# The channel-mean and channel-variance path of branch A's layer norm: vector-engine pre-summing of the four channel tiles, its buffers, semaphores and schedule

A Trainium2 kernel in raw Bass, reviewed for correctness before it was run.

## The reference

~~~python
import jax, jax.numpy as jnp
from jax import lax
import numpy as np
D_MODEL = 1024
BATCH = 1
SEQ = 1024
DEPTH = 1
A_W = D_MODEL // 2
CONV_A = 31
B_W = D_MODEL // 2
CONV_B = 3
C_HEADS = 8
C_HEAD_DIM = 64
C_W = C_HEADS * C_HEAD_DIM
Q_BLOCK = 128
M_HEADS = 4
M_HEAD_DIM = 64
M_W = M_HEADS * M_HEAD_DIM
MEM_LEN = 256
N_BRANCH = 4
ALPHA = (2.0 * DEPTH) ** 0.25
BETA = (8.0 * DEPTH) ** -0.25
LN_EPS = 1e-5
SPLITS = (
    2 * A_W, A_W,
    B_W, B_W, B_W, B_W,
    C_W, C_W, C_W, C_HEADS, C_W,
    M_W, M_W,
    N_BRANCH * D_MODEL,
)
IN_COLS = sum(SPLITS)
SPLIT_CUTS = tuple(int(c) for c in np.cumsum(SPLITS)[:-1])
kernel_name = 'hybrid_gated_conformer_shortconv_fox_memxattn'
def _layer_norm(x, g, b):
    xf = x.astype(jnp.float32)
    mu = jnp.mean(xf, axis=-1, keepdims=True)
    var = jnp.mean(jnp.square(xf - mu), axis=-1, keepdims=True)
    y = ((xf - mu) * lax.rsqrt(var + LN_EPS)).astype(x.dtype)
    return y * g + b
def _causal_dwconv(x, w):
    k_width, ch = w.shape
    return lax.conv_general_dilated(
        x, w[:, None, :].astype(x.dtype), window_strides=(1,),
        padding=[(k_width - 1, 0)],
        dimension_numbers=('NWC', 'WIO', 'NWC'),
        feature_group_count=ch)
def _forgetting_attention(q, k, v, logf):
    bsz, seq, heads, dh = q.shape
    scale = dh ** -0.5
    cum = jnp.cumsum(logf, axis=1).transpose(0, 2, 1)
    outs = []
    for i in range(seq // Q_BLOCK):
        q0, end = i * Q_BLOCK, (i + 1) * Q_BLOCK
        s = jnp.einsum('bqhd,bkhd->bhqk', q[:, q0:end], k[:, :end]).astype(jnp.float32) * scale
        decay = cum[:, :, q0:end, None] - cum[:, :, None, :end]
        q_pos = q0 + jnp.arange(Q_BLOCK)
        k_pos = jnp.arange(end)
        causal = q_pos[:, None] >= k_pos[None, :]
        s = jnp.where(causal, s + decay, -jnp.inf)
        p = jax.nn.softmax(s, axis=-1).astype(v.dtype)
        outs.append(jnp.einsum('bhqk,bkhd->bqhd', p, v[:, :end]))
    return jnp.concatenate(outs, axis=1)
def _cross_attention(q, k, v):
    dh = q.shape[-1]
    s = jnp.einsum('bshd,bmhd->bhsm', q, k).astype(jnp.float32) * (dh ** -0.5)
    p = jax.nn.softmax(s, axis=-1).astype(v.dtype)
    return jnp.einsum('bhsm,bmhd->bshd', p, v)
def setup_inputs(seed: int = 0) -> dict:
    key = jax.random.key(seed)
    ks = jax.random.split(key, 20)
    f32 = jnp.float32
    nrm = lambda k, shape, scale: jax.random.normal(k, shape, f32) * scale
    return {
        'x': nrm(ks[0], (BATCH, SEQ, D_MODEL), 1.0),
        'mem': nrm(ks[1], (BATCH, MEM_LEN, D_MODEL), 1.0),
        'w_in': nrm(ks[2], (DEPTH, D_MODEL, IN_COLS), D_MODEL ** -0.5),
        'b_forget': jax.random.uniform(ks[3], (DEPTH, C_HEADS), f32, 1.0, 5.0),
        'conv_a_w': nrm(ks[4], (DEPTH, CONV_A, A_W), CONV_A ** -0.5),
        'conv_a_b': nrm(ks[5], (DEPTH, A_W), 0.02),
        'ln_a_g': 1.0 + nrm(ks[6], (DEPTH, A_W), 0.05),
        'ln_a_b': nrm(ks[7], (DEPTH, A_W), 0.02),
        'conv_b_w': nrm(ks[8], (DEPTH, CONV_B, B_W), CONV_B ** -0.5),
        'w_kv_mem': nrm(ks[9], (DEPTH, D_MODEL, 2 * M_W), D_MODEL ** -0.5),
        'mem_ln_g': 1.0 + nrm(ks[10], (D_MODEL,), 0.05),
        'mem_ln_b': nrm(ks[11], (D_MODEL,), 0.02),
        'p_a': nrm(ks[12], (DEPTH, A_W, D_MODEL), BETA * A_W ** -0.5),
        'p_b': nrm(ks[13], (DEPTH, B_W, D_MODEL), BETA * B_W ** -0.5),
        'p_c': nrm(ks[14], (DEPTH, C_W, D_MODEL), BETA * C_W ** -0.5),
        'p_m': nrm(ks[15], (DEPTH, M_W, D_MODEL), BETA * M_W ** -0.5),
        'w_out': nrm(ks[16], (DEPTH, D_MODEL, D_MODEL), BETA * D_MODEL ** -0.5),
        'ln_g': 1.0 + nrm(ks[17], (DEPTH, D_MODEL), 0.05),
        'ln_b': nrm(ks[18], (DEPTH, D_MODEL), 0.02),
    }
def reference(x, mem, w_in, b_forget, conv_a_w, conv_a_b, ln_a_g, ln_a_b, conv_b_w,
              w_kv_mem, mem_ln_g, mem_ln_b, p_a, p_b, p_c, p_m, w_out, ln_g, ln_b):
    bsz, seq, _ = x.shape
    mem_n = _layer_norm(mem, mem_ln_g, mem_ln_b)
    for l in range(DEPTH):
        proj = x @ w_in[l]
        (a_glu, a_gate, b_h, b_b, b_c, b_gate, c_q, c_k, c_v, c_f, c_gate,
         m_q, m_gate, g) = jnp.split(proj, SPLIT_CUTS, axis=-1)
        a_u, a_v = jnp.split(a_glu, 2, axis=-1)
        a = _causal_dwconv(a_u * jax.nn.sigmoid(a_v), conv_a_w[l]) + conv_a_b[l]
        a = jax.nn.silu(_layer_norm(a, ln_a_g[l], ln_a_b[l]))
        y_a = (a * jax.nn.silu(a_gate)) @ p_a[l]
        hb = b_b * _causal_dwconv(b_c * b_h, conv_b_w[l])
        y_b = (hb * jax.nn.silu(b_gate)) @ p_b[l]
        q = c_q.reshape(bsz, seq, C_HEADS, C_HEAD_DIM)
        k = c_k.reshape(bsz, seq, C_HEADS, C_HEAD_DIM)
        v = c_v.reshape(bsz, seq, C_HEADS, C_HEAD_DIM)
        logf = jax.nn.log_sigmoid((c_f + b_forget[l]).astype(jnp.float32))
        o_c = _forgetting_attention(q, k, v, logf).reshape(bsz, seq, C_W)
        y_c = (o_c * jax.nn.silu(c_gate)) @ p_c[l]
        mk, mv = jnp.split(mem_n @ w_kv_mem[l], 2, axis=-1)
        o_m = _cross_attention(
            m_q.reshape(bsz, seq, M_HEADS, M_HEAD_DIM),
            mk.reshape(bsz, MEM_LEN, M_HEADS, M_HEAD_DIM),
            mv.reshape(bsz, MEM_LEN, M_HEADS, M_HEAD_DIM)).reshape(bsz, seq, M_W)
        y_m = (o_m * jax.nn.silu(m_gate)) @ p_m[l]
        gates = jax.nn.sigmoid(g.reshape(bsz, seq, N_BRANCH, D_MODEL))
        merged = (gates[:, :, 0] * y_a + gates[:, :, 1] * y_b
                  + gates[:, :, 2] * y_c + gates[:, :, 3] * y_m)
        out = merged @ w_out[l]
        x = _layer_norm(ALPHA * x + out, ln_g[l], ln_b[l])
    return x
_drawn_inputs = setup_inputs
def setup_inputs(seed=0):
    import zlib
    import numpy as np
    out = dict(_drawn_inputs(seed))
    spreads = {}
    factors = {'mem': 5.878,
     'b_forget': 188.16,
     'conv_a_b': 64.0,
     'ln_a_g': 200.0,
     'ln_a_b': 200.0,
     'w_kv_mem': 5.636,
     'mem_ln_g': 8.0,
     'mem_ln_b': 22.44,
     'p_m': 5.514,
     'ln_b': 2.909,
     'conv_a_w': 2.865,
     'conv_b_w': 8.0,
     'p_b': 8.0,
     'p_c': 64.0}
    for name, (base, spread) in spreads.items():
        noise = np.random.default_rng([zlib.crc32(name.encode()), seed]).standard_normal(out[name].shape)
        drawn = base * np.exp(spread * noise) if base else spread * noise
        out[name] = __import__('jax').numpy.asarray(drawn.astype(out[name].dtype))
    for name, factor in factors.items():
        out[name] = (out[name] * factor).astype(out[name].dtype)
    return out
~~~

## The kernel before

This version passed the check below.

Parts that the change does not touch are left out, as marked.

~~~python
from contextlib import ExitStack
import concourse.bass as bass
from concourse import mybir
F32 = mybir.dt.float32
F32R = mybir.dt.float32r
ACT = mybir.ActivationFunctionType
ALU = mybir.AluOpType
AX = mybir.AxisListType
P = 128
BIG = 1.0e30
def hybrid_mixer(nc, xT, x, mem, w_in, b_forget, conv_a_wT, conv_a_b, ln_a_g, ln_a_b, conv_b_wT,
                 w_kv_mem, mem_ln_g, mem_ln_b, p_a, p_b, p_c, p_m, w_out, ln_g, ln_b, out):
    D, T = xT.shape
    KT = D // P
    HALF = T // 2
    NT = T // P
    DT = D // P
    CONV_A, A_W = conv_a_wT.shape[1], conv_a_wT.shape[0]
    CONV_B, B_W = conv_b_wT.shape[1], conv_b_wT.shape[0]
    PAD_A, PAD_B = CONV_A - 1, CONV_B - 1
    HEADS = b_forget.shape[0]
    DH = 64
    C_W = HEADS * DH
    MEM = mem.shape[0]
    MT = MEM // P
    M_W = w_kv_mem.shape[1] // 2
    M_HEADS = M_W // DH
    CT = A_W // P
    MP = M_W // P
    QSCALE = DH ** -0.5
    ALPHA = 2.0 ** 0.25
    EPS = 1e-5
# ... lines 33 to 41 left out
    PAIRS = ([("a_v", 0), ("a_u", 0), ("a_v", 1), ("a_u", 1)]
             + [(name, i) for i in range(2) for name in ("b_c", "b_h", "b_gate", "b_b")]
             + [("g", i) for i in range(4 * DT // 2)] + [("a_gate", 0), ("a_gate", 1)])
    NP = len(PAIRS)
    G0 = 12
    AG0 = NP - 2
    ORDER = (1, 5, 6, 2, 7, 3, 4)
    SEQ = [(u, p) for u in range(2, NP) for p in ORDER]
    NQ = len(SEQ)
    SLOT_OF = {up: j for j, up in enumerate(SEQ)}
    RING = 5
    COPY_NO, SUM_NO, TANH_NO = {}, {}, {}
# ... lines 54 to 60 left out
    S_ADDS = [(u, s) for u in range(2, NP) for s in (1, 3, 2, 4)]
    S_NO = {us: n + 1 for n, us in enumerate(S_ADDS)}
    GATE_PAIRS = [u for u in range(NP) if PAIRS[u][0] == "g"]
    S_C = 3
    S_M = S_C + 4 * CT
    S_P = S_M + 1
    BR_A, BR_B, BR_C, BR_M = 0, 1, 2, 3
    P_TILES = ([(BR_A, dt) for dt in range(DT)] + [(BR_B, dt) for dt in range(DT)] + [(BR_C, 0), (BR_C, 1)]
               + [(BR_M, dt) for dt in range(DT)] + [(BR_C, dt) for dt in range(2, DT)])
    S_END = S_P + len(P_TILES)
    TILE = {S_P + n: bd for n, bd in enumerate(P_TILES)}
    S_OF = {bd: s for s, bd in TILE.items()}
    IN_M = 2 * DT
# ... lines 74 to 80 left out
    CONV_OPS = 2 * (CONV_A - 1)
    assert at == CONV_OPS * CT
    ADD_NO, ADDM_NO = {}, {}
# ... lines 84 to 88 left out
    BASE = (nc.sbuf_base + 63) // 64 * 64
    KB = 1024
    def at_(name, shape, dt, off):
        return nc.alloc_sbuf_tensor_at(name, shape, dt, offset=BASE + off)
    KH = KT // 2
# ... lines 94 to 103 left out
    slot = [at_(f"slot{i}", [P, 2, T], F32, o * KB) for i, o in enumerate((108, 116, 16, 48))]
    t_hi = [at_(f"t{i + 1}_hi", [P, KH, HALF], F32R, (124 + 16 * i) * KB) for i in range(4)]
    t_lo = [at_(f"t{i + 1}_lo", [P, KH, HALF], F32R, (132 + 16 * i) * KB) for i in range(4)]
    WA = PAD_A + T
    glu = at_("glu", [P, CT, WA], F32, 188 * KB)
    r11 = at_("r11", [P, KH, HALF], F32, 132 * KB)
    r12 = at_("r12", [P, KH, HALF], F32, 164 * KB)
    r21 = at_("r21", [P, KH, HALF], F32, 180 * KB)
    r22 = at_("r22", [P, KH, HALF], F32, 172 * KB)
    t2_raw = at_("t2_raw", [P, KH, HALF], F32, 148 * KB)
    first_hi = [at_(f"first_hi{i}", [P, KH, P], F32R, (82 + 2 * i) * KB) for i in range(3)]
    first_lo = [at_(f"first_lo{i}", [P, KH, P], F32R, (116 + 2 * i) * KB) for i in range(3)]
    ln_hi = [at_(f"ln_hi{i}", [P, T], F32R, (16, 48)[i] * KB) for i in range(2)]
    ln_lo = [at_(f"ln_lo{i}", [P, T], F32R, (20, 52)[i] * KB) for i in range(2)]
    ln_sq = [at_(f"ln_sq{i}", [P, T], F32, (20, 52)[i] * KB) for i in range(2)]
    w_raw = at_("w_raw", [P, 2, KT, P], F32, 64 * KB)
    w_hi = at_("w_hi", [P, 2, KT, P], F32R, 72 * KB)
    w_lo = at_("w_lo", [P, 2, KT, P], F32R, 80 * KB)
    z_raw = at_("z_raw", [P, CT, T], F32, 88 * KB)
    z_lo = at_("z_lo", [P, CT, T], F32R, 88 * KB)
    z_hi = at_("z_hi", [P, CT, T], F32R, 128 * KB)
    wkv = at_("wkv", [P, KT, 2 * M_W], F32, 124 * KB)
    memT = at_("memT", [P, KT, MEM], F32, 140 * KB)
    mem_sb = at_("mem_sb", [P, MT, D], F32, 148 * KB)
    wf_stack = at_("wf_stack", [P, KT, P], F32R, 156 * KB)
    negcum = at_("negcum", [HEADS, T], F32, 160 * KB)
    f_z = at_("f_z", [HEADS, T], F32, 164 * KB)
# ... lines 131 to 216 left out
    cum_dram = nc.dram_tensor("cum_scratch", [HEADS, T], F32, kind="Internal").ap()
    g_dram = nc.dram_tensor("gate_scratch", [4 * DT, P, T], F32, kind="Internal").ap()
    z_dram = nc.dram_tensor("z_scratch", [2 * CT, P, T], F32, kind="Internal").ap()
    ctx = ExitStack()
    with ctx:
        pj = ctx.enter_context(nc.psum_tensor("pj", [P, 4, HALF], F32))
        pt = ctx.enter_context(nc.psum_tensor("pt", [P, 2, HALF], F32))
        po = ctx.enter_context(nc.psum_tensor("po", [P, 2, HALF], F32))
# ... lines 225 to 232 left out
        def sem(name):
            return ctx.enter_context(nc.semaphore(name))
# ... lines 235 to 254 left out
        s_pad = sem("glu_padded")
        s_conv0 = sem("conv_first_taps")
        s_conv = sem("conv_steps")
        s_cwa = sem("conv_weights_scaled")
        s_bp = sem("b_product_made")
        s_b0 = sem("b_first_tap")
        s_bt = sem("b_taps")
        s_sg = sem("pair_silu_made")
        s_bz = sem("b_gated")
        s_zs = sem("z_made")
        s_zst = sem("z_stored")
        s_gst = [sem(f"gates_stored{i}") for i in range(2)]
        s_lmh = sem("ln_operand_hi_made")
        s_lml = sem("ln_operand_lo_made")
        s_lmm = sem("ln_mean_steps")
        s_lvm = sem("ln_var_steps")
        s_sd = sem("ln_std")
        s_rs = sem("ln_rstd")
        s_lnc = sem("ln_centred")
        s_sq = sem("ln_squared")
        s_an = sem("a_scaled")
        s_ag = sem("a_affine")
        s_at = sem("a_tanh")
        s_as = sem("a_silu_made")
        s_x12 = sem("x_block_12_loaded_again")
# ... lines 280 to 351 left out
        F_STEPS = 9
        STK_HEAD = 3
        STK_PAIR = 2 * STK_HEAD
        X_M = 2 * CT + 2
        UNITS = 2 * NT
# ... lines 357 to 360 left out
        TB_HEAD = sum(len(batches(i)) for i in range(NT))
        TB_PAIR = 2 + 2 * TB_HEAD
        def tb_before(u):
            return 2 + (u // NT) * TB_HEAD + sum(len(batches(i)) for i in range(u % NT))
        PV_PAIR = 2 * (NT // 2)
        assert TB_PAIR % 2 == 0
        M_FILL = [(S_M, h, k, KT) for h in range(2) for k in range(KT)]
        M_FILL += [(s, h, k, CT) for s in range(S_P, S_P + IN_M) for h in range(2) for k in range(CT)]
        PER = len(M_FILL) // (2 * NT)
        assert PER * 2 * NT == len(M_FILL)
        M_ENDS, P_ENDS, M_SPLITS = {}, {}, {0: [S_M + 1]}
# ... lines 372 to 567 left out
        def _(pe):
# ... lines 569 to 610 left out
                    dst = bank_x(u)
                pe.wait_ge(s_rlo, j + 1)
                if u == 2 and p in (5, 6, 7, 4):
                    pe.wait_ge(s_xbl, {5: 6, 6: 7, 7: 8, 4: 9}[p])
                for k in range(KH):
                    hi, lo = x_block(p, k)
                    w_h, w_l = ring_hi[:, j % RING, k, :], ring_lo[:, j % RING, k, :]
                    nc.tensor.matmul(dst, w_h, hi, start=k == 0 and p in (1, 2, 5), stop=False, skip_group_check=True)
                    nc.tensor.matmul(dst, w_h, lo, start=False, stop=False, skip_group_check=True)
                    mm = nc.tensor.matmul(dst, w_l, hi, start=False, stop=k == KH - 1,
                                          skip_group_check=True)
                mm.then_inc(s_prod, 1)
            def channel_step(ct, done):
                for h in range(2):
                    for r in (ln_hi[ct % 2], ln_lo[ct % 2]):
                        mm = nc.tensor.matmul(po[:, h, :], ones_ln[:, :], r[:, h * HALF:(h + 1) * HALF],
                                              start=ct == 0 and r is ln_hi[0], stop=ct == CT - 1 and r is ln_lo[1])
                mm.then_inc(done, 1)
            for g in range(8):
                u, n, h = g // 2 % 2, g % 2, g // 4
                for k in range(KT):
                    e = 4 * u + 2 * n + k // KH
                    if h == 0 and k % KH == 0:
                        pe.wait_ge(s_elo, e + 1)
                    if g == 0 and k in (0, 2, KH):
                        pe.wait_ge(s_xbl, k // 2 + 1)
                    if g == 4 and k % KH == 0:
                        pe.wait_ge(s_xbl, 4 + k // KH)
                    w_h, w_l = first_w(e)
                    nc.tensor.matmul(bank(g), w_h[:, k % KH, :], xT_hi[:, h, k, :], start=k == 0, stop=False)
                    nc.tensor.matmul(bank(g), w_h[:, k % KH, :], xT_lo[:, h, k, :], start=False, stop=False)
                    mm = nc.tensor.matmul(bank(g), w_l[:, k % KH, :], xT_hi[:, h, k, :], start=False, stop=k == KT - 1)
                mm.then_inc(s_grp, 1)
            for j in range(NQ):
                for ct, (u, i) in enumerate(((AG0 - 4, 3), (AG0 - 4, 4), (AG0 - 3, 0), (AG0 - 3, 1))):
                    if here(j, u, i):
                        if ct == 0:
                            pe.wait_ge(s_cst, 3)
                        pe.wait_ge(s_lml, ct + 1)
                        channel_step(ct, s_lmm)
                for ct, (u, i) in enumerate(((AG0 - 2, 1), (AG0 - 2, 2), (AG0 - 1, 0), (AG0 - 1, 1))):
                    if here(j, u, i):
                        if ct == 0:
                            pe.wait_ge(s_lnc, CT)
                        pe.wait_ge(s_lml, CT + ct + 1)
                        channel_step(ct, s_lvm)
                product(j)
            def hs(h):
                return slice(h * HALF, (h + 1) * HALF)
            def k_steps(s, j, h, k0, k1, bank, nk=KT):
                for k in range(k0, k1):
                    for e, piece in enumerate(pieces(nk)):
                        if h == 0 and k == piece.start:
                            pe.wait_ge(s_wlo, 2 * s + 1 + e)
                    hi, lo = xT_hi[:, h, k, :], xT_lo[:, h, k, :]
                    nc.tensor.matmul(pj[:, bank, :], w_hi[:, j % 2, k, :], hi, start=k == 0, stop=False)
                    nc.tensor.matmul(pj[:, bank, :], w_hi[:, j % 2, k, :], lo, start=False, stop=False)
                    mm = nc.tensor.matmul(pj[:, bank, :], w_lo[:, j % 2, k, :], hi, start=False, stop=k == nk - 1)
# ... lines 669 to 725 left out
            def scores(c, u):
# ... lines 727 to 731 left out
                L = max(i + 1, 2) * P
# ... lines 733 to 824 left out
            TB, PV, UN = TB_PAIR * CT, PV_PAIR * CT, UNITS * CT
# ... lines 826 to 911 left out
        SUM_IN = {5: 1, 6: 2, 7: 3, 3: 4}
# ... lines 913 to 915 left out
        def _(act):
            def x_hi(n, dst, src):
                nc.scalar.activation(dst, src, ACT.Copy).then_inc(s_xbh, 1)
            def w_hi_make(j):
                u, p = SEQ[j]
# ... lines 921 to 926 left out
                else:
                    act.wait_ge(s_wp[u % 2], w_count(u))
                nc.scalar.activation(ring_hi[:, j % RING, :, :], w_src(u, p), ACT.Copy).then_inc(s_rhi, 1)
            def copy(u, p):
                act.wait_ge(s_prod, SLOT_OF[u, p] + 1)
                if u > 2:
                    act.wait_ge(s_sum, SUM_NO[u - 1, {1: 2, 5: 7, 6: 3}[p]])
                dst, src = {1: (cp1, bank_x(u)), 5: (cp5, bank_z(u)), 6: (cp6, bank_x(u))}[p]
                nc.scalar.activation(dst[:, :], src, ACT.Copy).then_inc(s_copy, 1)
            def homes(u):
                name = PAIRS[u][0]
# ... lines 938 to 941 left out
            def tanh_first(u):
# ... lines 943 to 945 left out
                if u == 10:
                    act.wait_ge(s_zst, 32)
                if u == AG0:
                    act.wait_ge(s_an, CT)
                if u == AG0 + 1:
                    act.wait_ge(s_zst, 16 * (CT + 2))
                act.wait_ge(s_sum, SUM_NO[u, 7])
                nc.scalar.activation(dst[:, 1, HALF:T], src[:, 1, HALF:T], ACT.Tanh, scale=0.5).then_inc(s_tanh, 1)
# ... lines 954 to 959 left out
                    op.then_inc(s_xfree[u % 2], 1)
                nc.scalar.activation(dst[:, 0, :], src[:, 0, :], ACT.Tanh, scale=0.5).then_inc(s_tanh, 1)
            def conv_first(ct):
                act.wait_ge(s_cwa, 1)
                act.wait_ge(s_pad, CT)
                act.wait_ge(s_glu, 6)
                act.wait_ge(s_xfree[1], 1)
                if ct:
                    act.wait_ge(s_conv, CONV_OPS * ct)
                for h in range(2):
                    nc.scalar.activation(po[:, h, :], glu[:, ct, h * HALF:(h + 1) * HALF], ACT.Identity,
                                         scale=cwa[:, ct, 0:1], bias=cab[:, ct:ct + 1]).then_inc(s_conv0, 1)
            def mean_hi(ct):
                act.wait_ge(s_conv, CONV_OPS * CT)
                if ct >= 2:
                    act.wait_ge(s_lmm, ct - 1)
                else:
                    act.wait_ge(s_zst, 64)
                nc.scalar.activation(ln_hi[ct % 2][:, :], glu[:, ct, PAD_A:WA], ACT.Copy).then_inc(s_lmh, 1)
            def square_hi(ct):
                act.wait_ge(s_lnc, ct + 1)
                if ct >= 2:
                    act.wait_ge(s_lvm, ct - 1)
                nc.scalar.activation(ln_sq[ct % 2][:, :], glu[:, ct, PAD_A:WA], ACT.Square).then_inc(s_sq, 1)
                act.wait_ge(s_sq, ct + 1)
                nc.scalar.activation(ln_hi[ct % 2][:, :], ln_sq[ct % 2][:, :], ACT.Copy).then_inc(s_lmh, 1)
            def affine(ct):
                act.wait_ge(s_an, ct + 1)
                nc.scalar.activation(glu[:, ct, PAD_A:WA], glu[:, ct, PAD_A:WA], ACT.Identity,
                                     scale=lag[:, ct:ct + 1], bias=lab[:, ct:ct + 1]).then_inc(s_ag, 1)
            def a_tanh(ct):
                act.wait_ge(s_ag, ct + 1)
                if ct >= 2:
                    act.wait_ge(s_as, ct - 1)
                nc.scalar.activation(slot[3][:, ct % 2, :], glu[:, ct, PAD_A:WA], ACT.Tanh, scale=0.5).then_inc(s_at, 1)
            def split_w(sh, j, nk=KT, free=True):
                act.wait_ge(s_wld[j % 2], raw_count(sh, j))
                if free:
                    act.wait_ge(s_pj, 4 * sh + 2 * j - 2)
                for k in pieces(nk):
                    nc.scalar.activation(w_hi[:, j % 2, k, :], w_raw[:, j % 2, k, :], ACT.Copy).then_inc(s_whi, 1)
            def first_hi_make(e):
                if e < 4:
                    act.wait_ge(s_wp0[("11", "12", "2", "2")[e]], 16)
                else:
                    act.wait_ge(s_wp1[e // 2 % 2], 16)
                nc.scalar.activation(first_w(e)[0], first_src(e), ACT.Copy).then_inc(s_ehi, 1)
            def first_tanh(g):
                act.wait_ge(s_grp, g + 1)
# ... lines 1009 to 1043 left out
            for u in range(2, NP):
                name, pair_i = PAIRS[u]
                for i, p in enumerate(ORDER):
# ... lines 1047 to 1049 left out
                    if j + RING < NQ:
                        w_hi_make(j + RING)
                    if i == 0:
                        if PAIRS[u - 1][0] == "b_h":
                            for n in range(2):
                                act.wait_ge(s_bp, 2 * (PAIRS[u - 1][1] + 1))
                                act.wait_ge(s_xfree[1], (u - 1) // 2)
                                ct = 2 * PAIRS[u - 1][1] + n
                                nc.scalar.activation(slot[1][:, n, :], slot[0][:, n, :], ACT.Identity,
                                                     scale=cwb[:, ct, 2:3]).then_inc(s_b0, 1)
                    if i == 1 and u in (4, 12, 16, 20):
                        conv_first((u - 8) // 4 if u > 4 else 0)
                    if u == AG0 - 4 and i in (0, 4):
                        for ct in range(i // 2, i // 2 + 2):
                            mean_hi(ct)
                    if (u, i) in ((AG0 - 3, 3), (AG0 - 3, 4), (AG0 - 2, 2), (AG0 - 2, 3)):
                        square_hi(2 * (u - AG0 + 3) + i - (3, 2)[u - AG0 + 3])
                    if (u, i) == (AG0 - 1, 2):
                        act.wait_ge(s_lvm, CT)
                        act.wait_ge(s_fix, 1)
                        for h in range(2):
                            op = nc.scalar.activation(slot[2][:, 0, h * HALF:(h + 1) * HALF], po[:, h, :], ACT.Sqrt,
                                                      bias=eps[:, 0:1])
                        op.then_inc(s_sd, 1)
                    if u == AG0 and i < CT:
                        affine(i)
                        a_tanh(i)
                    if (u, i) == (AG0 + 1, 2):
                        act.wait_ge(s_rlo, NQ)
                        split_w(0, 0, free=False)
                    if (u, i) == (AG0 + 1, 5):
                        act.wait_ge(s_x12, 16)
                        act.wait_ge(s_sg, 2 * 2 + 2)
                        act.wait_ge(s_xfree[0], NP // 2 - 1)
                        nc.scalar.activation(xT_hi[:, 1, 0:KH, :], x12_raw[:, :, :], ACT.Copy).then_inc(s_x12h, 1)
                    if p == 3 and (u, p) in TANH_NO:
                        tanh_first(u)
                    if p == 4 and (u, p) in TANH_NO:
                        tanh_rest(u)
                    if p == 4 and name == "b_c":
                        act.wait_ge(s_prod, j + 1)
                        act.wait_ge(s_sum, SUM_NO[u, 3])
                        nc.scalar.activation(slot[0][:, 1, 0:HALF], bank_x(u), ACT.Copy).then_inc(s_xfree[0], 1)
            def evac_half(s, bank, h, func, scale):
                act.wait_ge(s_pj, 2 * s + h + 1)
# ... lines 1095 to 1098 left out
            act.wait_ge(s_wfs, 1)
            nc.scalar.activation(wf_stack[:, :, 0:HEADS], wf_raw[:, :, :], ACT.Copy).then_inc(s_fa, 1)
            split_w(0, 1, free=False)
            act.wait_ge(s_ms, MT)
            act.wait_ge(s_fix, 1)
            nc.scalar.activation(rstd[:, 0:MT], mv[:, :, 1], ACT.Sqrt, bias=eps[:, 0:1]).then_inc(s_mr, 1)
            for h in range(2):
                act.wait_ge(s_f, h + 1)
                nc.scalar.activation(f_l[:, h * HALF:(h + 1) * HALF], po[32:32 + HEADS, h, :],
                                     ACT.Copy).then_inc(s_fa, 1)
            act.wait_ge(s_fv, 1)
            nc.scalar.activation(f_abs[:, :], f_z[:, :], ACT.Abs).then_inc(s_fa, 1)
# ... lines 1111 to 1123 left out
            for m in range(MT):
                act.wait_ge(s_kv, MP + m + 1)
                nc.scalar.activation(vm_stack[:, m, :, 0, :],
                                     pt[:, m, 0:M_W].rearrange("p (h d) -> p h d", d=DH), ACT.Copy).then_inc(s_kvh, 1)
            def raw_half(s, h, dst, scale):
                act.wait_ge(s_pj, 2 * s + h + 1)
                nc.scalar.activation(dst[:, h * HALF:(h + 1) * HALF], pj[:, h, :], ACT.Copy,
                                     scale=scale).then_inc(s_pjfree, 1)
            def out_shift(a, n, count, first=False):
                b, o = DH * a, DH * (1 - a)
                act.wait_ge(s_pv, count + 1)
                if not first:
                    act.wait_ge(s_oadd, count)
                nc.scalar.activation(otmp[b:b + DH, :], po[o:o + DH, n % 2, 0:2 * P], ACT.Copy).then_inc(s_osh, 1)
            def q_hi(a, src, dst):
                b = DH * a
                nc.scalar.activation(dst[b:b + DH, a, :], src[b:b + DH, :], ACT.Copy).then_inc(s_stkh, 1)
            def k_hi(a, halves=range(2)):
                b = DH * a
                for half in halves:
                    r = DH * (a ^ half)
                    nc.scalar.activation(k_stack_hi[r:r + DH, a, :], k_raw[b:b + DH, :], ACT.Copy).then_inc(s_stkh, 1)
            def exp(c, u):
                i = u % NT
# ... lines 1148 to 1151 left out
            def turned_hi(c, u):
                i = u % NT
                for n, slots in enumerate(batches(i)):
# ... lines 1155 to 1157 left out
                    nc.scalar.activation(
                        pT_hi[:, slots[0]:slots[-1] + 1, (i % 2) * P:(i % 2 + 1) * P],
                        pt[:, (tb_before(u) + n) % 2, 0:len(slots) * P].rearrange("p (k q) -> p k q", q=P),
                        ACT.Copy).then_inc(s_thi, 1)
            def pair(c, last):
                s = 4 * c
# ... lines 1164 to 1217 left out
            TB, PV, UN = TB_PAIR * CT, PV_PAIR * CT, UNITS * CT
# ... lines 1219 to 1247 left out
            for w in range(2 * NT):
# ... lines 1249 to 1270 left out
                if w in (11, 12):
# ... lines 1272 to 1274 left out
                    for k in (2 * w - 22, 2 * w - 21):
                        nc.scalar.activation(z_hi[:, k, :], z_raw[:, k, :], ACT.Copy).then_inc(s_zh, 1)
                if w == 13:
                    act.wait_ge(s_zpre, CT + 1)
                    nc.scalar.activation(zm_hi[:, 0, :], zm_raw[:, 0, :], ACT.Copy).then_inc(s_zh, 1)
            mturned_hi(2 * NT - 1)
            m_shift(NT - 1)
            act.wait_ge(s_zpre, CT + MP)
            nc.scalar.activation(zm_hi[:, 1, :], zm_raw[:, 1, :], ACT.Copy).then_inc(s_zh, 1)
            def merged_hi_make(k):
                if k < 2:
                    act.wait_ge(s_addm, ADDM_NO[S_OF[BR_M, k]])
                else:
                    act.wait_ge(s_add, ADD_NO[S_OF[BR_C, k]])
                nc.scalar.activation(merged_hi[:, k, :], merged[:, k, :], ACT.Copy, scale=0.5).then_inc(s_gh, 1)
            def wout_hi_make(k):
                act.wait_ge(s_wo[k], 16)
                if k == KT - 1:
                    act.wait_ge(s_pj, 2 * S_OF[BR_M, DT - 1] + 2)
                nc.scalar.activation(wout_hi[k][:, :], wout_raw[k][:, :], ACT.Copy).then_inc(s_woh, 1)
            for s in range(S_P + IN_M + 2, S_END):
                split_w(s // 2, s % 2, p_k(s))
# ... lines 1297 to 1307 left out
        def _(pool):
            def lo_make(j):
                u, p = SEQ[j]
                pool.wait_ge(s_rhi, j + 1)
                nc.gpsimd.tensor_tensor(ring_lo[:, j % RING, :, :], w_src(u, p), ring_hi[:, j % RING, :, :],
                                        ALU.subtract).then_inc(s_rlo, 1)
            def s_make(u, n):
                a11, a12, a21, a22 = w_src(u, 1), w_src(u, 2), w_src(u, 7), w_src(u, 4)
                s1 = w_src(u, 5)
                if n == 1:
                    if u > 2:
                        pool.wait_ge(s_rlo, SLOT_OF[u - 1, 5] + 1)
                        pool.wait_ge(s_sadd, S_NO[u - 1, 2])
                    pool.wait_ge(s_wp[u % 2], w_count(u))
                    dst, in0, in1, op = s1, a21, a22, ALU.add
                elif n == 3:
                    pool.wait_ge(s_sadd, S_NO[u, 1])
                    dst, in0, in1, op = a21, a11, a21, ALU.subtract
                elif n == 2:
                    pool.wait_ge(s_sadd, S_NO[u, 3])
                    pool.wait_ge(s_rlo, SLOT_OF[u, 1] + 1)
                    dst, in0, in1, op = a11, s1, a11, ALU.subtract
                else:
                    pool.wait_ge(s_sadd, S_NO[u, 2])
                    pool.wait_ge(s_rlo, SLOT_OF[u, 2] + 1)
                    dst, in0, in1, op = a12, a12, a11, ALU.subtract
                nc.gpsimd.tensor_tensor(dst, in0, in1, op).then_inc(s_sadd, 1)
            nc.gpsimd.memset(ident[:, :], 0.0).then_inc(s_cst, 1)
            pool.wait_ge(s_cst, 1)
            nc.gpsimd.affine_select(out=ident[:, :], in_=ident[:, :], compare_op=ALU.not_equal, fill=1.0, base=0,
                                    pattern=[[-1, P]], channel_multiplier=1).then_inc(s_cst, 1)
            nc.gpsimd.memset(ones_ln[:, :].bitcast(mybir.dt.uint32), (127 - (A_W.bit_length() - 1)) << 23
                             ).then_inc(s_cst, 1)
            for e in range(8):
                pool.wait_ge(s_ehi, e + 1)
                nc.gpsimd.tensor_tensor(first_w(e)[1], first_src(e), first_w(e)[0], ALU.subtract).then_inc(s_elo, 1)
            for u in range(2, NP):
# ... lines 1345 to 1352 left out
                        s_make(u, 4)
            def split_w(s, j, nk=KT):
                for e, k in enumerate(pieces(nk)):
                    pool.wait_ge(s_whi, 2 * s + e + 1)
                    nc.gpsimd.tensor_tensor(w_lo[:, j % 2, k, :], w_raw[:, j % 2, k, :], w_hi[:, j % 2, k, :],
                                            ALU.subtract).then_inc(s_wlo, 1)
            pool.wait_ge(s_sum, SUM_NO[NP - 1, 2])
            split_w(0, 0)
            pool.wait_ge(s_sum, SUM_NO[NP - 1, 3])
            split_w(1, 1)
            pool.wait_ge(s_prod, NQ)
            nc.gpsimd.memset(f_one[:, :], 1.0).then_inc(s_fone, 1)
            pool.wait_ge(s_lvm, CT)
            nc.gpsimd.memset(maskc[:, :], 0.0).then_inc(s_bd, 1)
            pool.wait_ge(s_bd, 1)
            nc.gpsimd.affine_select(out=maskc[:, :], in_=maskc[:, :], compare_op=ALU.is_ge, fill=-BIG, base=0,
                                    pattern=[[-1, P]], channel_multiplier=1).then_inc(s_bd, 1)
            pool.wait_ge(s_bd, 2)
            def diag_bias(c, u):
                a, i = u // NT % 2, u % NT
                if i == 0:
                    pool.wait_ge(s_bias[a], 16 * (c + 1 + u // UNITS))
                pool.wait_ge(s_dm, UNITS * c + u)
                nc.gpsimd.tensor_tensor(bdiag[:, u % 2, :], bias[:, a, i * P:(i + 1) * P], maskc[:, :],
                                        ALU.add).then_inc(s_bd, 1)
            split_w(2, 2)
            pool.wait_ge(s_bias[0], 16)
            for u in range(2):
                nc.gpsimd.tensor_tensor(bdiag[:, u, :], bias[:, 0, u * P:(u + 1) * P], maskc[:, :],
                                        ALU.add).then_inc(s_bd, 1)
            split_w(3, 3)
            def pair(c, last):
                for k in range(UNITS):
                    if k + 2 < UNITS or not last:
                        diag_bias(c, k + 2)
                    if k % 4 == 0:
                        split_w(4 * c + 4 + k // 4, 4 + k // 4)
                pool.wait_ge(s_oadd, PV_PAIR * (c + 1))
                pool.wait_ge(s_pjfree, 8 * c + 14)
                z = z_raw[:, bass.ds(c, 1), :].rearrange("p o t -> p (o t)")
                nc.gpsimd.tensor_tensor(z, z, sg[:, :], ALU.mult).then_inc(s_zpre, 1)
# ... lines 1394 to 1396 left out
            def add_back(s):
                br, dt = TILE[s]
                pool.wait_ge(s_pjfree, 2 * s + 2)
                if br == BR_C:
                    pool.wait_ge(s_add, ADD_NO[S_OF[BR_B, dt]])
                    if dt >= 2:
                        pool.wait_ge(s_addm, ADDM_NO[S_OF[BR_M, dt]])
                nc.gpsimd.tensor_tensor(merged[:, dt, :], merged[:, dt, :], gate_at[gate_home[s]][:, :],
                                        ALU.add).then_inc(s_add, 1)
            for s in range(S_P, S_END + 2):
                if s < S_END:
# ... lines 1408 to 1411 left out
        def _(dve):
# ... lines 1413 to 1420 left out
            def result(u, p):
# ... lines 1422 to 1442 left out
                else:
                    dve.wait_ge(s_copy, COPY_NO[u, 6])
                    out_, in0, in1 = dst[:, 0, HALF:T], bank_z(u), cp6[:, :]
                nc.vector.tensor_tensor(out_, in0, in1, ALU.add).then_inc(s_sum, 1)
            def x_lo(n, dst, src, hi):
                dve.wait_ge(s_xbh, n)
                nc.vector.tensor_tensor(dst, src, hi, ALU.subtract).then_inc(s_xbl, 1)
            def glu_part(u, part):
                n0 = 2 * PAIRS[u][1]
                dst = glu[:, n0:n0 + 2, PAD_A:WA]
                dve.wait_ge(s_tanh, TANH_NO[u - 1, 4])
                if part == 0:
                    dve.wait_ge(s_sum, SUM_NO[u, 3])
                    nc.vector.scalar_tensor_tensor(out=dst[:, 0, :], in0=slot[0][:, 0, :], scalar=1.0, in1=slot[1][:, 0, :],
                                                   op0=ALU.add, op1=ALU.mult).then_inc(s_glu, 1)
                elif part == 1:
                    dve.wait_ge(s_sum, SUM_NO[u, 7])
# ... lines 1460 to 1519 left out
            for ct in range(CT):
                nc.vector.memset(glu[:, ct, 0:PAD_A], 0.0).then_inc(s_pad, 1)
            def first_glu(g):
                h = g // 4
                dve.wait_ge(s_grp, g + 1)
                dve.wait_ge(s_tanh0, 2 * h + g % 2 + 1)
                nc.vector.scalar_tensor_tensor(out=glu[:, g % 2, PAD_A + h * HALF:PAD_A + (h + 1) * HALF],
                                               in0=slot[0][:, g % 2, h * HALF:(h + 1) * HALF], scalar=1.0, in1=bank(g),
                                               op0=ALU.add, op1=ALU.mult).then_inc(s_glu, 1)
            first_glu(2)
            dve.wait_ge(s_xbt, 4)
# ... lines 1531 to 1538 left out
            for u in range(2, NP):
                name, pair_i = PAIRS[u]
                before = PAIRS[u - 1][0]
                for i, p in enumerate(ORDER):
# ... lines 1543 to 1560 left out
                    if before == "b_h" and i in (1, 2):
                        for n in range(2):
# ... lines 1563 to 1568 left out
                            nc.vector.scalar_tensor_tensor(out=slot[1][:, n, i:T], in0=slot[0][:, n, 0:T - i],
                                                           scalar=cwb[:, ct, 2 - i:3 - i], in1=slot[1][:, n, i:T],
                                                           op0=ALU.mult, op1=ALU.add).then_inc(s_bt, 1)
                    if before == "b_gate" and i < 2:
                        for part in ((2, 0), (1,))[i]:
# ... lines 1574 to 1589 left out
                        dve.wait_ge(s_prod, j + 1)
                        nc.vector.tensor_tensor(slot[3][:, 1, 0:HALF], bank_x(u), slot[1][:, 1, 0:HALF],
                                                ALU.mult).then_inc(s_xfree[1], 1)
                        dve.wait_ge(s_xfree[1], u // 2)
                        dve.wait_ge(s_xfree[0], u // 2)
                        nc.vector.scalar_tensor_tensor(out=slot[3][:, 1, :], in0=slot[3][:, 1, :], scalar=0.5,
                                                       in1=slot[0][:, 1, :], op0=ALU.mult, op1=ALU.mult
                                                       ).then_inc(s_zs, 1)
                    if u in CONV_UNITS:
                        first, count = CONV_UNITS[u]
                        for n in range(first + count * i // 7, first + count * (i + 1) // 7):
                            conv_op(n // CONV_OPS, n % CONV_OPS)
                    if (u, i) in ((AG0 - 4, 1), (AG0 - 4, 5)):
                        for ct in (i // 2, i // 2 + 1):
                            dve.wait_ge(s_lmh, ct + 1)
                            nc.vector.tensor_tensor(ln_lo[ct % 2][:, :], glu[:, ct, PAD_A:WA], ln_hi[ct % 2][:, :],
                                                    ALU.subtract).then_inc(s_lml, 1)
                    if (u, i) == (AG0 - 3, 2):
                        dve.wait_ge(s_lmm, CT)
                        for ct in range(CT):
                            for h in range(2):
                                v = glu[:, ct, PAD_A + h * HALF:PAD_A + (h + 1) * HALF]
                                op = nc.vector.tensor_tensor(v, v, po[:, h, :], ALU.subtract)
                            op.then_inc(s_lnc, 1)
                    if (u, i) in ((AG0 - 3, 4), (AG0 - 3, 5), (AG0 - 2, 3), (AG0 - 2, 4)):
                        ct = 2 * (u - AG0 + 3) + i - (4, 3)[u - AG0 + 3]
                        dve.wait_ge(s_lmh, CT + ct + 1)
                        nc.vector.tensor_tensor(ln_lo[ct % 2][:, :], ln_sq[ct % 2][:, :], ln_hi[ct % 2][:, :],
                                                ALU.subtract).then_inc(s_lml, 1)
                    if u == AG0 - 1 and i >= 3:
                        dve.wait_ge(s_sd, 1)
                        c = slice((i - 3) * 2 * P, (i - 2) * 2 * P)
                        nc.vector.reciprocal(slot[2][:, 1, c], slot[2][:, 0, c]).then_inc(s_rs, 1)
                    if u == AG0 and i < CT:
                        dve.wait_ge(s_rs, 4)
                        v = glu[:, i, PAD_A:WA]
                        nc.vector.tensor_tensor(v, v, slot[2][:, 1, :], ALU.mult).then_inc(s_an, 1)
                    if u == AG0 and i >= 2 and i - 2 < CT:
                        ct = i - 2
                        v = glu[:, ct, PAD_A:WA]
# ... lines 1630 to 1688 left out
            dve.wait_ge(s_fa, 5)
            nc.vector.tensor_scalar(f_u[:, :], f_e[:, :], 1.0, None, ALU.add).then_inc(s_fv, 1)
            dve.wait_ge(s_fv, 2)
            nc.vector.scalar_tensor_tensor(out=f_e[:, :], in0=f_u[:, :], scalar=1.0, in1=f_e[:, :],
# ... lines 1693 to 1698 left out
            dve.wait_ge(s_fv, 5)
            nc.vector.tensor_tensor(f_l[:, :], f_l[:, :], f_e[:, :], ALU.add).then_inc(s_fv, 1)
            nc.vector.tensor_scalar(f_z[:, :], f_z[:, :], -1.0, 0.0, ALU.mult, ALU.max).then_inc(s_fv, 1)
            dve.wait_ge(s_fv, 7)
            nc.vector.tensor_tensor(f_l[:, :], f_l[:, :], f_z[:, :], ALU.add).then_inc(s_fv, 1)
            dve.wait_ge(s_fone, 1)
            dve.wait_ge(s_fv, 8)
            nc.vector.tensor_tensor_scan(negcum[:, :], f_one[:, :], f_l[:, :], 0.0, ALU.mult,
                                         ALU.add).then_inc(s_fv, 1)
            raw_evac(1, 1, k_raw)
            def km_lo_part(c, a):
# ... lines 1710 to 1838 left out
            TB, PV, UN = TB_PAIR * CT, PV_PAIR * CT, UNITS * CT
# ... lines 1840 to 1970 left out
def kernel(**inputs):
# ... lines 1972 to 1989 left out
    args = {name: nc.dram_tensor(f"in_{name}", a.shape, F32, kind="ExternalInput").ap() for name, a in arrays.items()}
    out = nc.dram_tensor("out_y", x.shape, F32, kind="ExternalOutput").ap()
# ... lines 1992 to 1995 left out
~~~

## The change

The layer norm over branch A's 512 channels used to split each of the four channel tiles into hi and lo parts and run ones-matmuls on every one. The new version adds the four tiles in fp32 on the vector engine first, spreading those adds over the units right after convolution tiles 1, 2 and 3 finish. It then splits and multiplies only the total, once for the mean and once for the variance. That removes three quarters of the splitting copies and ones-matmuls, and lets the centring and squaring start earlier.

~~~diff
--- before.py
+++ after.py
@@ -112,11 +112,12 @@
     r22 = at_("r22", [P, KH, HALF], F32, 172 * KB)
     t2_raw = at_("t2_raw", [P, KH, HALF], F32, 148 * KB)
     first_hi = [at_(f"first_hi{i}", [P, KH, P], F32R, (82 + 2 * i) * KB) for i in range(3)]
     first_lo = [at_(f"first_lo{i}", [P, KH, P], F32R, (116 + 2 * i) * KB) for i in range(3)]
-    ln_hi = [at_(f"ln_hi{i}", [P, T], F32R, (16, 48)[i] * KB) for i in range(2)]
-    ln_lo = [at_(f"ln_lo{i}", [P, T], F32R, (20, 52)[i] * KB) for i in range(2)]
-    ln_sq = [at_(f"ln_sq{i}", [P, T], F32, (20, 52)[i] * KB) for i in range(2)]
+    ln_sum = at_("ln_sum", [P, T], F32, 16 * KB)
+    ln_hi = [at_(f"ln_{n}_hi", [P, T], F32R, o * KB) for n, o in (("mean", 48), ("var", 20))]
+    ln_lo = [at_(f"ln_{n}_lo", [P, T], F32R, o * KB) for n, o in (("mean", 52), ("var", 48))]
+    ln_sq = [at_(f"ln_sq{i}", [P, T], F32, o * KB) for i, o in enumerate((16, 20, 48, 52))]
     w_raw = at_("w_raw", [P, 2, KT, P], F32, 64 * KB)
     w_hi = at_("w_hi", [P, 2, KT, P], F32R, 72 * KB)
     w_lo = at_("w_lo", [P, 2, KT, P], F32R, 80 * KB)
     z_raw = at_("z_raw", [P, CT, T], F32, 88 * KB)
@@ -263,8 +264,10 @@
         s_bz = sem("b_gated")
         s_zs = sem("z_made")
         s_zst = sem("z_stored")
         s_gst = [sem(f"gates_stored{i}") for i in range(2)]
+        s_lsum = sem("ln_channels_added")
+        s_qsum = sem("ln_squares_added")
         s_lmh = sem("ln_operand_hi_made")
         s_lml = sem("ln_operand_lo_made")
         s_lmm = sem("ln_mean_steps")
         s_lvm = sem("ln_var_steps")
@@ -619,13 +622,13 @@
                     nc.tensor.matmul(dst, w_h, lo, start=False, stop=False, skip_group_check=True)
                     mm = nc.tensor.matmul(dst, w_l, hi, start=False, stop=k == KH - 1,
                                           skip_group_check=True)
                 mm.then_inc(s_prod, 1)
-            def channel_step(ct, done):
+            def channel_sum(hi, lo, done):
                 for h in range(2):
-                    for r in (ln_hi[ct % 2], ln_lo[ct % 2]):
+                    for r in (hi, lo):
                         mm = nc.tensor.matmul(po[:, h, :], ones_ln[:, :], r[:, h * HALF:(h + 1) * HALF],
-                                              start=ct == 0 and r is ln_hi[0], stop=ct == CT - 1 and r is ln_lo[1])
+                                              start=r is hi, stop=r is lo)
                 mm.then_inc(done, 1)
             for g in range(8):
                 u, n, h = g // 2 % 2, g % 2, g // 4
                 for k in range(KT):
@@ -641,20 +644,16 @@
                     nc.tensor.matmul(bank(g), w_h[:, k % KH, :], xT_lo[:, h, k, :], start=False, stop=False)
                     mm = nc.tensor.matmul(bank(g), w_l[:, k % KH, :], xT_hi[:, h, k, :], start=False, stop=k == KT - 1)
                 mm.then_inc(s_grp, 1)
             for j in range(NQ):
-                for ct, (u, i) in enumerate(((AG0 - 4, 3), (AG0 - 4, 4), (AG0 - 3, 0), (AG0 - 3, 1))):
-                    if here(j, u, i):
-                        if ct == 0:
-                            pe.wait_ge(s_cst, 3)
-                        pe.wait_ge(s_lml, ct + 1)
-                        channel_step(ct, s_lmm)
-                for ct, (u, i) in enumerate(((AG0 - 2, 1), (AG0 - 2, 2), (AG0 - 1, 0), (AG0 - 1, 1))):
-                    if here(j, u, i):
-                        if ct == 0:
-                            pe.wait_ge(s_lnc, CT)
-                        pe.wait_ge(s_lml, CT + ct + 1)
-                        channel_step(ct, s_lvm)
+                if here(j, AG0 - 4, 4):
+                    pe.wait_ge(s_cst, 3)
+                    pe.wait_ge(s_lml, 1)
+                    channel_sum(ln_hi[0], ln_lo[0], s_lmm)
+                if here(j, AG0 - 2, 1):
+                    pe.wait_ge(s_lnc, CT)
+                    pe.wait_ge(s_lml, 2)
+                    channel_sum(ln_hi[1], ln_lo[1], s_lvm)
                 product(j)
             def hs(h):
                 return slice(h * HALF, (h + 1) * HALF)
             def k_steps(s, j, h, k0, k1, bank, nk=KT):
@@ -968,22 +967,18 @@
                     act.wait_ge(s_conv, CONV_OPS * ct)
                 for h in range(2):
                     nc.scalar.activation(po[:, h, :], glu[:, ct, h * HALF:(h + 1) * HALF], ACT.Identity,
                                          scale=cwa[:, ct, 0:1], bias=cab[:, ct:ct + 1]).then_inc(s_conv0, 1)
-            def mean_hi(ct):
-                act.wait_ge(s_conv, CONV_OPS * CT)
-                if ct >= 2:
-                    act.wait_ge(s_lmm, ct - 1)
-                else:
-                    act.wait_ge(s_zst, 64)
-                nc.scalar.activation(ln_hi[ct % 2][:, :], glu[:, ct, PAD_A:WA], ACT.Copy).then_inc(s_lmh, 1)
-            def square_hi(ct):
+            def mean_hi():
+                act.wait_ge(s_lsum, CT - 1)
+                act.wait_ge(s_zst, 64)
+                nc.scalar.activation(ln_hi[0][:, :], ln_sum[:, :], ACT.Copy).then_inc(s_lmh, 1)
+            def square(ct):
                 act.wait_ge(s_lnc, ct + 1)
-                if ct >= 2:
-                    act.wait_ge(s_lvm, ct - 1)
-                nc.scalar.activation(ln_sq[ct % 2][:, :], glu[:, ct, PAD_A:WA], ACT.Square).then_inc(s_sq, 1)
-                act.wait_ge(s_sq, ct + 1)
-                nc.scalar.activation(ln_hi[ct % 2][:, :], ln_sq[ct % 2][:, :], ACT.Copy).then_inc(s_lmh, 1)
+                nc.scalar.activation(ln_sq[ct][:, :], glu[:, ct, PAD_A:WA], ACT.Square).then_inc(s_sq, 1)
+            def var_hi():
+                act.wait_ge(s_qsum, CT - 1)
+                nc.scalar.activation(ln_hi[1][:, :], ln_sum[:, :], ACT.Copy).then_inc(s_lmh, 1)
             def affine(ct):
                 act.wait_ge(s_an, ct + 1)
                 nc.scalar.activation(glu[:, ct, PAD_A:WA], glu[:, ct, PAD_A:WA], ACT.Identity,
                                      scale=lag[:, ct:ct + 1], bias=lab[:, ct:ct + 1]).then_inc(s_ag, 1)
@@ -1058,15 +1053,16 @@
                                 nc.scalar.activation(slot[1][:, n, :], slot[0][:, n, :], ACT.Identity,
                                                      scale=cwb[:, ct, 2:3]).then_inc(s_b0, 1)
                     if i == 1 and u in (4, 12, 16, 20):
                         conv_first((u - 8) // 4 if u > 4 else 0)
-                    if u == AG0 - 4 and i in (0, 4):
-                        for ct in range(i // 2, i // 2 + 2):
-                            mean_hi(ct)
-                    if (u, i) in ((AG0 - 3, 3), (AG0 - 3, 4), (AG0 - 2, 2), (AG0 - 2, 3)):
-                        square_hi(2 * (u - AG0 + 3) + i - (3, 2)[u - AG0 + 3])
+                    if (u, i) == (AG0 - 4, 1):
+                        mean_hi()
+                    if u == AG0 - 3 and i < CT:
+                        square(i)
+                    if (u, i) == (AG0 - 3, 5):
+                        var_hi()
                     if (u, i) == (AG0 - 1, 2):
-                        act.wait_ge(s_lvm, CT)
+                        act.wait_ge(s_lvm, 1)
                         act.wait_ge(s_fix, 1)
                         for h in range(2):
                             op = nc.scalar.activation(slot[2][:, 0, h * HALF:(h + 1) * HALF], po[:, h, :], ACT.Sqrt,
                                                       bias=eps[:, 0:1])
@@ -1361,9 +1357,9 @@
             pool.wait_ge(s_sum, SUM_NO[NP - 1, 3])
             split_w(1, 1)
             pool.wait_ge(s_prod, NQ)
             nc.gpsimd.memset(f_one[:, :], 1.0).then_inc(s_fone, 1)
-            pool.wait_ge(s_lvm, CT)
+            pool.wait_ge(s_lvm, 1)
             nc.gpsimd.memset(maskc[:, :], 0.0).then_inc(s_bd, 1)
             pool.wait_ge(s_bd, 1)
             nc.gpsimd.affine_select(out=maskc[:, :], in_=maskc[:, :], compare_op=ALU.is_ge, fill=-BIG, base=0,
                                     pattern=[[-1, P]], channel_multiplier=1).then_inc(s_bd, 1)
@@ -1598,24 +1594,34 @@
                     if u in CONV_UNITS:
                         first, count = CONV_UNITS[u]
                         for n in range(first + count * i // 7, first + count * (i + 1) // 7):
                             conv_op(n // CONV_OPS, n % CONV_OPS)
-                    if (u, i) in ((AG0 - 4, 1), (AG0 - 4, 5)):
-                        for ct in (i // 2, i // 2 + 1):
-                            dve.wait_ge(s_lmh, ct + 1)
-                            nc.vector.tensor_tensor(ln_lo[ct % 2][:, :], glu[:, ct, PAD_A:WA], ln_hi[ct % 2][:, :],
-                                                    ALU.subtract).then_inc(s_lml, 1)
-                    if (u, i) == (AG0 - 3, 2):
-                        dve.wait_ge(s_lmm, CT)
-                        for ct in range(CT):
+                    if (u, i) in ((16, 0), (20, 0), (AG0 - 4, 0)):
+                        ct = (u - 12) // 4
+                        dve.wait_ge(s_conv, CONV_OPS * (ct + 1))
+                        if ct > 1:
+                            dve.wait_ge(s_lsum, ct - 1)
+                        nc.vector.tensor_tensor(ln_sum[:, :], ln_sum[:, :] if ct > 1 else glu[:, 0, PAD_A:WA],
+                                                glu[:, ct, PAD_A:WA], ALU.add).then_inc(s_lsum, 1)
+                    if (u, i) == (AG0 - 4, 2):
+                        dve.wait_ge(s_lmh, 1)
+                        nc.vector.tensor_tensor(ln_lo[0][:, :], ln_sum[:, :], ln_hi[0][:, :],
+                                                ALU.subtract).then_inc(s_lml, 1)
+                    if u == AG0 - 4 and i >= 5:
+                        dve.wait_ge(s_lmm, 1)
+                        for ct in range(2 * i - 10, 2 * i - 8):
                             for h in range(2):
                                 v = glu[:, ct, PAD_A + h * HALF:PAD_A + (h + 1) * HALF]
                                 op = nc.vector.tensor_tensor(v, v, po[:, h, :], ALU.subtract)
                             op.then_inc(s_lnc, 1)
-                    if (u, i) in ((AG0 - 3, 4), (AG0 - 3, 5), (AG0 - 2, 3), (AG0 - 2, 4)):
-                        ct = 2 * (u - AG0 + 3) + i - (4, 3)[u - AG0 + 3]
-                        dve.wait_ge(s_lmh, CT + ct + 1)
-                        nc.vector.tensor_tensor(ln_lo[ct % 2][:, :], ln_sq[ct % 2][:, :], ln_hi[ct % 2][:, :],
+                    if u == AG0 - 3 and 2 <= i < 2 + CT - 1:
+                        dve.wait_ge(s_sq, i)
+                        if i > 2:
+                            dve.wait_ge(s_qsum, i - 2)
+                        nc.vector.tensor_tensor(ln_sum[:, :], ln_sum[:, :], ln_sq[i - 1][:, :], ALU.add).then_inc(s_qsum, 1)
+                    if (u, i) == (AG0 - 3, 6):
+                        dve.wait_ge(s_lmh, 2)
+                        nc.vector.tensor_tensor(ln_lo[1][:, :], ln_sum[:, :], ln_hi[1][:, :],
                                                 ALU.subtract).then_inc(s_lml, 1)
                     if u == AG0 - 1 and i >= 3:
                         dve.wait_ge(s_sd, 1)
                         c = slice((i - 3) * 2 * P, (i - 2) * 2 * P)
~~~

## The check

The check is the build for the chip, then a run in the instruction-level simulator with its race detector on. The run must end, and the outputs must be finite and agree with the reference within bounds. The ways it can end:

A. it passes
B. a data race: two accesses to the same memory (SBUF, PSUM or DRAM) that nothing orders, a PSUM bank conflict among them
C. a semaphore race: a wait that different increments can meet, or an increment or clear that is not ordered with a wait and can change what the wait sees
D. deadlock or hang: instructions wait on each other for ever, whether the build finds the cycle, the simulator stops, or the run times out
E. NaN or inf turns up in an output or on the way
F. wrong values: finite, but they differ from the reference by more than the check allows
G. a read of memory that was never written or still holds another tile's data, or an access out of bounds
H. the build refuses the kernel: no space, an operand or instruction that the hardware rules do not allow, or a check of the builder such as low-precision accumulation
I. the chip stops the program with an error

## The review, before the run

Constants: D = 1024, so DT = 8, NP = 4+8+16+2 = 30, AG0 = 28, CT = 4, CONV_OPS = 60. The affected units are 16, 20 and 24–27.

**Buffer overlays (KB offsets).** `ln_sum` and `ln_sq[0]` are both at 16. `ln_sq[1]` and the variance hi are at 20. The mean hi, `ln_sq[2]` and the variance lo are at 48. The mean lo and `ln_sq[3]` are at 52. Each reuse:
- `square(0)` overwrites `ln_sum`. The last read of the mean total makes `ln_lo[0]` (s_lml 1). PE waits on that, DVE waits on s_lmm 1, and ACT waits on `s_lnc, ct + 1`. This chain is closed.
- Sharing 16 KB between `ln_sum` and `ln_sq[0]` is intended. The adds at i = 2, 3, 4 take `ln_sq[1..3]` on top of square 0.
- `square(2)` and `square(3)` overwrite the mean hi and lo. The PE reads end at s_lmm, before s_lnc 3 and 4.
- `var_hi` overwrites `ln_sq[1]` only after s_qsum 3.
- The variance lo overwrites `ln_sq[2]` after s_lmh 2, which itself follows s_qsum 3.
- The sqrt into 16 and the later tanh into 48/52 are on ACT after `s_lvm, 1`. The reciprocal into 20 follows s_sd.

**Least trusted place: the early write of `ln_sum`.** DVE now writes 16 KB (`slot[2]`, half 0) at (16, 0). The old code first wrote there at (24, 0), after `s_zst, 64`. The visible branch-B z lines write `slot[3]`, and the mean hi at 48 still waits for `s_zst, 64`. The mean lo at 52 inherits that through s_lmh. The gate pairs run from unit 12 to 27, and the old LN used both slots during units 24–27, so gates do not appear to live there. The visible semaphores suggest that any earlier branch-B use of `slot[2]` ended in DVE reads that had waited on ACT. Some `homes` lines are hidden, so a small race risk remains.

**Convolution boundary.** At (16, 0), (20, 0) and (24, 0), DVE waits for its own `s_conv` at 120, 180 and 240. This would hang itself if a tile finished later in DVE's program. `conv_first` for tiles 1, 2, 3 is issued at units 12, 16, 20 with `s_conv, CONV_OPS * ct`, so tiles end with units 15, 19 and 23. The convolution block also precedes the sum in the same step. `glu[:, ct]` is not written by the next tile's convolution.

**Counts.**
- s_lsum: three increments, waits 1 and 2 on DVE, 3 on ACT.
- s_lnc: two per step at i = 5, 6, giving 4; squares wait 1..4.
- s_sq: 4 increments, waits 2, 3, 4.
- s_qsum: 3 increments, waits 1, 2, 3.
- s_lmh and s_lml: 2 each.
- s_lmm and s_lvm: 1 each; the visible ACT and Pool waits on s_lvm were lowered to 1.

The same-engine read-after-write cases on `ln_sum` have explicit waits, which the Trainium skill's VectorE page says are needed.

**Progress.** For the mean, DVE (24,0) feeds ACT (24,1), DVE (24,2), PE (24,4) and DVE (24,5). For the variance, ACT squares at (25,0..3), DVE adds at (25,2..4), `var_hi` is at (25,5), the lo at (25,6), PE at (26,1) and the sqrt at (27,2). Every dependency points to an earlier step, and the five-deep ring was filled before the PE stall. No cycle is visible.

**PSUM.** `po[:, h, :]` is one full bank per half. Each half now has hi with start and lo with stop. The Trainium skill's PSUM page says a starting matmul clears the bank's status bits, so old convolution data cannot leak in. PE waits for s_lml 1 after the last convolution op. The variance matmuls wait for `s_lnc, CT` after DVE's reads.

**Build and numerics.** Shapes are all [P, T]. F32R operands still come from ACT copies and DVE subtractions, as before. Two more semaphores and new names are unlikely to exceed a limit. Adding four fp32 tiles costs rounding near 2^-24. The 1/512 weight still gives the mean of 512 channels, and the squares are of centred values.

Chances: A 88%, B 4%, C 1%, D 3%, E 0.5%, F 1.5%, G 1%, H 0.7%, I 0.3%.

Forecast: A.

## The result

The version read memory that it had not written, or went out of bounds.

~~~text
RuntimeError: Attempt to read data for sbuf tensor ln_sum_84 (id: 41) accessed memory that's potentially conflicting with
  - ln_sq0_89 (line 92, 
~~~

## The repair

A later version passed the same check. Against the failing version:

~~~diff
--- before.py
+++ after.py
@@ -110,19 +110,19 @@
     r12 = at_("r12", [P, KH, HALF], F32, 164 * KB)
     r21 = at_("r21", [P, KH, HALF], F32, 180 * KB)
     r22 = at_("r22", [P, KH, HALF], F32, 172 * KB)
     t2_raw = at_("t2_raw", [P, KH, HALF], F32, 148 * KB)
     first_hi = [at_(f"first_hi{i}", [P, KH, P], F32R, (82 + 2 * i) * KB) for i in range(3)]
     first_lo = [at_(f"first_lo{i}", [P, KH, P], F32R, (116 + 2 * i) * KB) for i in range(3)]
     ln_sum = at_("ln_sum", [P, T], F32, 16 * KB)
     ln_hi = [at_(f"ln_{n}_hi", [P, T], F32R, o * KB) for n, o in (("mean", 48), ("var", 20))]
     ln_lo = [at_(f"ln_{n}_lo", [P, T], F32R, o * KB) for n, o in (("mean", 52), ("var", 48))]
-    ln_sq = [at_(f"ln_sq{i}", [P, T], F32, o * KB) for i, o in enumerate((16, 20, 48, 52))]
+    ln_sq = [ln_sum] + [at_(f"ln_sq{i}", [P, T], F32, o * KB) for i, o in ((1, 20), (2, 48), (3, 52))]
     w_raw = at_("w_raw", [P, 2, KT, P], F32, 64 * KB)
     w_hi = at_("w_hi", [P, 2, KT, P], F32R, 72 * KB)
     w_lo = at_("w_lo", [P, 2, KT, P], F32R, 80 * KB)
     z_raw = at_("z_raw", [P, CT, T], F32, 88 * KB)
     z_lo = at_("z_lo", [P, CT, T], F32R, 88 * KB)
     z_hi = at_("z_hi", [P, CT, T], F32R, 128 * KB)
     wkv = at_("wkv", [P, KT, 2 * M_W], F32, 124 * KB)
     memT = at_("memT", [P, KT, MEM], F32, 140 * KB)
     mem_sb = at_("mem_sb", [P, MT, D], F32, 148 * KB)
~~~

## Why

The fault is one buffer allocated under two names, written through one and read through the other. The change makes two separate allocations at the same offset:

`ln_sum = at_("ln_sum", [P, T], F32, 16 * KB)`

`ln_sq = [at_(f"ln_sq{i}", [P, T], F32, o * KB) for i, o in enumerate((16, 20, 48, 52))]`

The first entry of the second line, `ln_sq0`, covers exactly the bytes of `ln_sum`. The error text names this pair: the read was "for sbuf tensor ln_sum_84", and the conflicting tensor is "ln_sq0_89".

Order of events, with AG0 = 28 (units 24 and 25 are AG0 - 4 and AG0 - 3):

1. In the mean phase, `ln_sum` is written and read only under its own name: the three adds, `mean_hi`, and the subtraction into `ln_lo[0]`. `ln_sq0` has not been written yet, so no read can conflict with it.
2. `square(0)` waits for s_lnc 1. That increment follows s_lmm 1, which follows s_lml 1, so every mean-phase read of `ln_sum` is over.
3. `square(0)` writes `ln_sq[ct][:, :]` with ct = 0. The bytes at 16 KB were now last written as `ln_sq0`.
4. At unit 25, i = 2, the vector engine waits for s_sq 2 and runs `nc.vector.tensor_tensor(ln_sum[:, :], ln_sum[:, :], ln_sq[i - 1][:, :], ALU.add)`. Its first input asks for square 0 under the name `ln_sum`. No write through `ln_sum` has come since step 3, so the simulator refuses the read.

The later adds, `var_hi` and the subtraction into `ln_lo[1]` also read `ln_sum`, but the first add would have written it under that name again. The first add is therefore the read that fits. The printed message is cut off and does not name the instruction, so this placement comes from the order of the code.

The repair changes one line: `ln_sq = [ln_sum] + [at_(f"ln_sq{i}", [P, T], F32, o * KB) for i, o in ((1, 20), (2, 48), (3, 52))]`. Entry 0 is now the `ln_sum` tensor itself. `square(0)` writes the same handle that the add reads. The other three squares keep their offsets 20, 48 and 52.

This cures what the check objects to, since the code now states the sharing. It moves no byte and changes no wait. Address, shape and dtype of square 0 are as before, so the values computed are those the failing version was set to compute. The diff holds nothing unrelated. The repaired version passed with the race detector on, so the other overlays, the semaphore counts and the lowered s_lvm waits held in that run.

## On a chip

Nothing shown points to harm on a chip: both names give the same address, shape and dtype, and the wait for s_sq 2 orders the add after square 0. Only the checker's record of which tensor owns the bytes objects. This rests on the code and on the repaired version passing with the same addresses; no run on a chip is shown.

## The review in hindsight

The review looked at the exact place and passed it: "Sharing 16 KB between `ln_sum` and `ln_sq[0]` is intended. The adds at i = 2, 3, 4 take `ln_sq[1..3]` on top of square 0." It assumed that bytes written under one tensor name may be read under another as long as address and order are right. The rest of its overlay pass asked whether a new write could land before an old read had finished. It never asked under which handle each read's data had last been written.

The code before the change showed the safe form. `ln_sq` and `ln_lo` shared offsets 20 and 52, yet each was written through its own name before being read through that name. In the new code, listing writer handle and reader handle for the 16 KB region gives `ln_sq[0]` written by `square(0)`, then `ln_sum` read by the first add, with no `ln_sum` write between.

Nothing contradicts the ordering and counting work: the repaired version passed with those lines unchanged. The least-trusted place, the early write of `ln_sum` over `slot[2]`, was not the fault. Case G was given 1%.

## What to carry to other kernels

When a change overlays tensors at fixed offsets, list for each region the handle of every write and every read in order. Check that each read's bytes were last written through the same tensor: here the simulator refused a read that failed this, although address, shape, dtype and semaphores were all right. If data is meant to pass from one name to another in place, reuse the one tensor object instead of allocating a second at the same offset, and keep the waits that order the reads and writes.
